# A change to a kernel

A Trainium2 kernel in raw Bass. Each change is traced through the code before it is run; then its result is given, and at the end why.

## The inputs

From the reference program:

~~~python
D_MODEL = 1024
BATCH = 1
SEQ = 256
DEPTH = 1
GRID_W = 64
NA_HEADS = 8
NA_HEAD_DIM = 64
NA_WIN_ROWS_MAX = 8
NA_WIN_COLS = 16
NA_WIDTH = NA_HEADS * NA_HEAD_DIM
MLA_HEADS = 8
MLA_Q_RANK = 256
MLA_KV_RANK = 128
MLA_NOPE_DIM = 64
MLA_ROPE_DIM = 32
MLA_V_DIM = 64
MLA_QK_DIM = MLA_NOPE_DIM + MLA_ROPE_DIM
MLA_WIDTH = MLA_HEADS * MLA_V_DIM
ROPE_THETA = 10000.0
ATTN_BLOCK = 128
IN_SPLITS = (NA_WIDTH, NA_WIDTH, NA_WIDTH, MLA_Q_RANK, MLA_KV_RANK, MLA_ROPE_DIM, D_MODEL, D_MODEL)
IN_COLS = 3 * NA_WIDTH + MLA_Q_RANK + MLA_KV_RANK + MLA_ROPE_DIM + 2 * D_MODEL
N_EXPERTS = 64
TOP_K = 8
N_GROUPS = 8
TOPK_GROUPS = 4
EXPERT_FF = 256
SHARED_FF = 256
ROUTED_SCALE = 2.5
MOE_CHUNK = 128
EPS = 1e-6
NEG_BIG = -1e30
DEPTH_2 = 2
CTX_LEN = 256
CHUNK = 128
A_HEADS = 4
A_HEAD_DIM = 128
A_W = A_HEADS * A_HEAD_DIM
B_GROUPS = 4
B_GROUP_DIM = 128
B_W = B_GROUPS * B_GROUP_DIM
AB_IN = 3 * A_W + 2 * B_W
AB_OUT = A_W + B_W
C_HEADS = 16
C_KV_HEADS = 4
C_HEAD_DIM = 64
def setup_inputs(seed=0):
    out = dict(first_inputs(seed))
    for name, value in second_inputs(seed + 1).items():
        if name != "x":
            out[name + "_2"] = value
    return out
def setup_inputs(seed=0):
    import zlib
    import numpy as np
    out = dict(_drawn_inputs(seed))
    spreads = {}
    factors = {'g_norm1': 8.0,
     'g_na_q': 8.0,
     'g_na_k': 8.0,
     'na_rpb': 8.0,
     'g_q_lat': 8.0,
     'w_uq': 3.748,
     'g_kv_lat': 8.0,
     'g_mla_q': 8.0,
     'g_mla_k': 8.0,
     'ctx_2': 4.189,
     'norm_g_2': 7.477,
     'ada_b_2': 3.0,
     'v_norm_g_2': 8.0,
     'spatial_b_2': 8.0,
     'sink_logit_2': 8.0,
     'final_g_2': 2.884}
    for name, (base, spread) in spreads.items():
        noise = np.random.default_rng([zlib.crc32(name.encode()), seed]).standard_normal(out[name].shape)
        drawn = base * np.exp(spread * noise) if base else spread * noise
        out[name] = __import__('jax').numpy.asarray(drawn.astype(out[name].dtype))
    for name, factor in factors.items():
        out[name] = (out[name] * factor).astype(out[name].dtype)
    return out
~~~

## The kernel

This version passes the check below. Parts that the changes do not touch are left out, as marked.

~~~python
from contextlib import ExitStack
import numpy as np
import concourse.bass as bass
from concourse import mybir
ALU = mybir.AluOpType
ACT = mybir.ActivationFunctionType
F32 = mybir.dt.float32
BF16 = mybir.dt.bfloat16
F32R = mybir.dt.float32r
I32 = mybir.dt.int32
U32 = mybir.dt.uint32
AXX = mybir.AxisListType.X
P = 128
D = 1024
KT = D // P
# ... lines 16 to 24 left out
SLAB = 2048
RING = 11
# ... lines 27 to 49 left out
    at, out = 0, []
# ... lines 51 to 55 left out
LATE = dict(n3=1, v=2, n4=3)
# ... lines 57 to 82 left out
AFTER_HALF = {(int(row.split(":")[0]), half): [step_of(word) for word in part.split()]
              for row in CONTEXT.split("\n") for half, part in enumerate(row.split(":")[1].split("|"))}
# ... lines 85 to 94 left out
C_WIDTHS = dict(fold=32, bones=P, fold64=64, ident=P, tri=P, iota=P, namask=64, invf=1, gtri=64,
                codes=NONE, caps=NONE, by_row=E, by_col=1, expert=1)
C2_WIDTHS = dict(dft_c=256, dft_l=2 * 256, cos2=256, sin2=256, wmask=2 * 512)
V_WIDTHS = dict(c=8, c2=16, b_ada=48, g1=8, gq=1, gk=1, gql=2, gkv=1, gmq=1, gmk=1, g2=8, ng2=16,
                b2=48, vg=4, fg=8, ebias=64, sink=16)
def offsets(widths):
    at, out = 0, {}
# ... lines 102 to 105 left out
C_AT, C_W = offsets(C_WIDTHS)
C2_AT, C2_W = offsets(C2_WIDTHS)
# ... lines 108 to 114 stand in the diff
        sems = {}
        def S(name):
            if name not in sems:
                sems[name] = ctx.enter_context(nc.semaphore(name))
            return sems[name]
        ring = sb("ring", [P, RING, SLAB])
        xT = sb("resid", [P, 2, KT, T])
        hT = sb("hT", [P, KT, 2 * T])
        cs = sb("cs", [P, C_W])
        ve = sb("ve", [P, V_W])
# ... lines 125 to 131 stand in the diff
        gs = sb("gs", [P, 8, 2])
        ones = sb("ones", [P, P])
        rstd = sb("rstd", [P, 512])
        stat = sb("stat", [P, 512])
        with nc.sbuf_tensor("halves", [P, 2, 2, 1024], F32R) as halves:
            pass
        arena = sb("arena", [P, ARENA])
        def ar(at, n, *dims, parts=P, lo=0):
            v = arena[lo:lo + parts, at:at + n]
            if len(dims) == 2:
                v = v.rearrange("p (a b) -> p a b", a=dims[0])
            if len(dims) == 3:
                v = v.rearrange("p (a b c) -> p a b c", a=dims[0], b=dims[1])
            return v
        def cc(name, a=0, b=None):
            src, at = (cs, C_AT) if name in C_AT else (cs2, C2_AT)
            lo, hi = at[name]
            if src is cs2 and lo >= DFT_W:
                src, lo, hi = cs_late, lo - DFT_W, hi - DFT_W
            return src[:, lo + a:(hi if b is None else lo + b)]
        def vv(name, a=0, b=None):
            lo, hi = V_AT[name]
            return ve[:, lo + a:(hi if b is None else lo + b)]
# ... lines 155 to 158 left out
        qm = ar(8192, 2048, 8, 256)
        km = ar(10240, 2048, 8, 256)
# ... lines 161 to 167 stand in the diff
        rope_s = ar(14592, 256)
        pr = sb("pr", [P, 2, 1024])
        pT = sb("pT", [P, 2, 1024])
        att = sb("att", [P, 4, 8])
# ... lines 172 to 181 left out
        first_slab = ar(7680, SLAB, 8, 256)
# ... lines 183 to 249 left out
        rows = ar(12792, KT * (T + 1), KT, T + 1)
# ... lines 251 to 279 left out
        def done(eng, name):
            b, n = place[name]
            eng.wait_ge(psum_done[b], n + 1)
        def bk(name):
            return bank[place[name][0]]
        def emptied(ins, name):
            ins.then_inc(psum_done[place[name][0]], 1)
# ... lines 287 to 355 left out
        def second_in(n):
            return S(f"second_in{slot_of[n]}")
# ... lines 358 to 360 left out
        slot_of = []
# ... lines 362 to 365 left out
        def new_slab(src):
            n = len(slabs)
            if src[0] == "exp" and not given:
                given.append(list(m for m in let_go if m >= n - RING))
# ... lines 370 to 373 left out
            slot_of.append(slot_of[old] if n >= RING else n)
            loads.append(sum(slot_of[m] == slot_of[n] for m in range(n + 1)))
            return n
        def ends(n, end):
            slab_end[n] = end
            let_go.append(n)
            if given:
                given[0].append(n)
        def na_head(h):
            b = 64 * (h % 2)
            return dict(q=lambda t: qk[b:b + 64, h // 2, t * P:(t + 1) * P], k=[qk[b:b + 64, 4 + h // 2, :]],
                        v=lambda j: vna[:, j, 64 * h:64 * h + 64], o=b)
        def mla_head(h):
            return dict(q=lambda t: qm[0:96, h, t * P:(t + 1) * P], k=[km[0:96, h, :]],
                        v=lambda j: vm[:, j, 64 * h:64 * h + 64], o=64 * (h % 2))
        def c_head(h):
            b, g = 64 * (h % 2), h // 8
            return dict(q=lambda t: q2[b:b + 64, h // 2, t * P:(t + 1) * P], k=[k2[b:b + 64, g, :]],
                        v=lambda j: v2[:, j, 128 * g + b:128 * g + b + 64], o=b)
        KINDS = dict(na=(8, na_head, 256), mla=(8, mla_head, 256), c=(16, c_head, 512))
# ... lines 394 to 396 left out
            return pr[:, (h % 4) // 2, 512 * (h % 2):512 * (h % 2) + 512]
        def turned_at(kind, h):
# ... lines 399 to 409 stand in the diff
                return ("first", j % 4), j // 4
            for n, (w, lo, count) in ADA_BATCHES.items():
                if w == which and lo <= j < lo + count:
                    return n, j - lo
        def batch_size(batch):
            return 2 if batch in FIRST_BATCHES else ADA_BATCHES[batch][2]
        EARLY = [("na", i) for i in range(4)] + [("mla", i) for i in range(4)]
        FIRST_FILL = [("ada2", j) for j in range(4)]
        FILL = [[("ada2", 4 + 2 * p + j) for j in range(2)] for p in range(8)]
        LAST_FILL = [("ada2", j) for j in range(20, 24)]
        loads = []
        block = ctx.enter_context(nc.Block())
        @block.tensor
        def _(pe):
# ... lines 424 to 434 left out
            def arrived(n):
                pe.wait_ge(slab_in[slot_of[n]], 16 * loads[n])
                return ring[:, slot_of[n], :]
# ... lines 438 to 440 left out
            def ada_slab(which, j):
                w, n = take_slab((which, j))
                w = w.rearrange("p (k c) -> p k c", k=8)
                batch, r = ada_batch(which, j)
                first, last = r == 0, r == batch_size(batch) - 1
                if first:
                    open_group((batch, "quarters"), 6)
                o = bk((batch, "quarters"))
                at = 15 - r if which == "ada1" else 22 - 2 * r
                for kk in range(2):
                    for g in range(4):
                        mm = mmul(o[32 * g:32 * g + 32, 0:256], (silc if which == "ada1" else silc2)[:, 4 * kk + g, at:at + 32],
                                  w[:, 4 * kk + g, :], start=first and kk == 0, stop=last and kk == 1)
                    if kk == 1:
                        if last:
                            close_group(mm, (batch, "quarters"))
                            ends(n, (batch, "quarters"))
                        else:
                            ada_reads[0] += 1
                            mm.then_inc(S("ada_read"), 1)
                            ends(n, ("ada_read", ada_reads[0]))
# ... lines 462 to 475 stand in the diff
                for t in range(2):
                    mm = mmul(o[:, 32 * t:32 * t + 32], quarters[:, t * P:(t + 1) * P], cc("fold"), start=True, stop=True)
                close_group(mm, (batch, "columns"))
# ... lines 479 to 486 left out
            def two_sums(tag, name, b, side=0):
                o = open_group(name, b)
                lo, hi = T * side, T * side + T
                pe.wait_ge(S(tag + "_part"), KT - 2)
                mmul(o[:, 0:T], ones[:], hT[:, 0, lo:hi], start=True, stop=False)
                pe.wait_ge(S(tag), KT)
                close_group(mmul(o[:, 0:T], ones[:], hT[:, KT - 1, lo:hi], start=False, stop=True), name)
            def h_tile(name, k):
                pe.wait_ge(S(name), k + 1)
            def eight(n):
                return ring[:, slot_of[n], :].rearrange("p (k c) -> p k c", k=8)
# ... lines 498 to 504 left out
            def t_tiles(tag, src, n_tiles, b, n_tok, ready=None):
# ... lines 506 to 516 left out
                ends(n, name)
# ... lines 518 to 574 left out
            def early_attention():
                ops = dict(na=pair_of_heads("na"), mla=pair_of_heads("mla"))
                def scores(p):
                    kind, i = EARLY[p]
                    ops[kind][0](i)
                def values(p):
# ... lines 581 to 587 stand in the diff
                for p, (kind, i) in enumerate(EARLY):
                    if p + 2 < len(EARLY):
# ... lines 590 to 592 left out
                    for f in FILL[p]:
                        ada_slab(*f)
# ... lines 595 to 597 left out
                ada_fold(2)
# ... lines 599 to 615 left out
            pe.wait_ge(S("constants_set"), 3)
            rms_sums("sum1", 0, 256, squared="sq1")
            pe.wait_ge(S("silu_c"), 1)
            in_at = {}
            def first_inputs(slab, t, ks):
# ... lines 621 to 627 left out
                if ks[-1] == KT - 1:
                    close_group(mm, name)
                    if t == 1:
                        ends(in_at[slab], name)
# ... lines 632 to 651 left out
            ada_fold(("first", 2))
            ada_slab("ada1", 3)
            two_ks(0, 2)
            ada_slab("ada1", 7)
            two_ks(1, 2)
            ada_fold(("first", 3))
# ... lines 658 to 664 left out
            for i in (0, 1):
                leave_to_vector(i)
# ... lines 667 to 673 left out
            ends(n, ("qk3", 1))
            _, n = take_slab(("in", 4))
            for i in (2, 3):
                leave_to_vector(i)
# ... lines 678 to 681 left out
            ends(n, ("vna0", 1))
            tok_tiles("vna1", ("in", 5), 2, [1, 2])
            for i in (4, 5):
                leave_to_vector(i)
            t_tiles("ql", ("in", 6), 2, [1, 2], 256)
            for i in (6, 7):
                leave_to_vector(i)
# ... lines 689 to 697 left out
                    mm = mmul(o[32 * g:32 * g + 32, 0:256], w[:, 4 * kk + g, P:P + 32], hT[:, 4 * kk + g, 0:256],
                              start=(kk == 0), stop=(kk == 1))
# ... lines 700 to 705 stand in the diff
            rms_sums("sum_kvl", 6, 256, tiles=1, src=lambda k: sqt[:, k, 256:512])
            done(pe, "krot4")
            o = open_group("krot", 4)
# ... lines 709 to 721 stand in the diff
            for g in range(4):
                o = open_group(("uq", g), 1 + g % 2)
                for h in range(2):
                    for k in range(2):
                        mm = mmul(o[0:96, 256 * h:256 * h + 256], w[:, k, 96 * (2 * g + h):96 * (2 * g + h) + 96],
# ... lines 727 to 732 stand in the diff
                o = open_group(("uk", g), 1 + g % 2)
                for h in range(2):
                    mm = mmul(o[0:64, 256 * h:256 * h + 256], w[:, 64 * (2 * g + h):64 * (2 * g + h) + 64],
                              lat[:, 2, :], start=True, stop=True)
                close_group(mm, ("uk", g))
            for t in range(2):
# ... lines 739 to 749 stand in the diff
                close_group(mmul(o[0:96, :], ones[0:96, 0:96], sqt[0:96, g % 2, :], start=True, stop=True), ("msum", 4 + g))
            def query_sums(g):
# ... lines 752 to 776 left out
            gate_part(5, 0, 1, range(4, KT))
            gate_part(5, 1, 2, range(0, 4))
# ... lines 779 to 786 stand in the diff
            query_sums(2)
            gate_part(6, 0, 0, range(4, KT))
            gate_part(6, 1, 7, range(0, 4))
# ... lines 790 to 797 stand in the diff
            done(pe, ("na", "o", 3))
            for half in range(2):
# ... lines 800 to 812 left out
                ends(na, ("pm", d))
                ends(nb, ("pm", d))
                if half == 0:
                    two_sums("sq3c", "sum3c", 7, side=1)
            for s in range(4):
# ... lines 818 to 827 left out
                ends(n, ("wo", 2 * s + 1))
# ... lines 829 to 831 left out
            def router(k):
                pe.wait_ge(S("rows"), k + 1)
                lo = 64 * (k % 2)
                return mmul(logits[lo:lo + 64, 0:T + 1], wr[:, k, :], rows[:, k, :], start=(k < 2), stop=(k >= KT - 2))
            for k in range(KT):
                mm = router(k)
# ... lines 838 to 953 left out
            def second_halves(ns):
                for n in ns:
                    if halved(slabs[n]):
                        before = sum(halved(slabs[i]) and slot_of[i] == slot_of[n] for i in range(n))
                        pe.wait_ge(second_in(n), 16 * before + 16)
# ... lines 959 to 1370 left out
        def _(sp):
            expert_of, early, second = {}, [], []
            def expert(r):
                if r >= E - UN:
                    return r - (E - UN)
                if r not in expert_of:
                    if not expert_of:
                        full(sp, "sum2")
                        sp.dma_start(idle_slab, slabs_d[slabs_at["ab"] + 4].rearrange("p (k c) -> p k c", k=8)).then_inc(S("idle_in"), 16)
# ... lines 1380 to 1387 left out
            def load(n):
# ... lines 1389 to 1395 left out
                if halved(src):
# ... lines 1397 to 1400 left out
                    if len(second) == len(UNITS[LAST][1]):
                        for i, at in second:
                            if room_of[i] is not None:
                                given_back(slab_end[room_of[i]])
                            sp.dma_start(ring[:, slot_of[i], 1024:2048], at[:, 1024:2048]).then_inc(second_in(i), 16)
# ... lines 1406 to 1409 left out
                if old is not None and slab_end[old] == ("pm", 7) and not early:
                    early.append(n)
                    done(sp, ("na", "s", 7))
                    sp.dma_start(keys_room[:, :], exp_d[expert(UNITS[0][1][0]), 0]).then_inc(S("early_in"), 16)
                if old is not None and slab_end[old] == ("wo", 7):
                    done(sp, ("wo", 7))
                    sp.dma_start(first_slab, slabs_d[slabs_at["ab"] + 2].rearrange("p (k c) -> p k c", k=8)).then_inc(S("first_in"), 16)
            sp.dma_start(xT[:, 0, :, :], x_d).then_inc(S("x_in"), 16)
# ... lines 1418 to 1421 left out
            with sp.If(more > 0):
                for n in spare:
                    given_back(slab_end[n])
                with sp.Fori(0, more) as m:
                    sp.wait_ge(S("more_done"), m + 1)
                    for u in range(UN):
                        r = sp.value_load(ranks[0:1, bass.ds(UN * m + u, 1)], min_val=0, max_val=E)
                        e = sp.value_load(order[0:1, bass.ds(r, 1)], min_val=0, max_val=E - 1)
                        for j in range(3):
                            for h in range(2):
                                sp.dma_start(ring[:, slot_of[spare[UN * j + u]], 1024 * h:1024 * h + 1024], exp_d[e, j, :, 1024 * h:1024 * h + 1024]).then_inc(S("more_in"), 16)
# ... lines 1433 to 1436 left out
            sp.dma_start(out_d[0, :, 0:512], outs[:, 0, 0:512]).then_inc(S("stored_left"), 16)
            sp.wait_ge(S("right_out"), 1)
            sp.dma_start(out_d[0, :, 512:1024], outs[:, 0, 512:1024]).then_inc(S("stored_left"), 16)
            sp.wait_ge(S("left_out"), 2)
            sp.dma_start(out_d[1, :, 0:512], outs[:, 1, 0:512]).then_inc(S("stored_left"), 16)
            sp.wait_ge(S("stored_left"), 48)
        @block.gpsimd
        def _(pool):
            g = nc.gpsimd
            g.memset(silc[:], 0.0).then_inc(S("constants_set"), 1)
# ... lines 1447 to 1455 stand in the diff
                if h == 2:
# ... lines 1457 to 1465 left out
                for t in range(TT):
                    r = braw[:, h, :]
                    rev = bass.AP(r.tensor, r.offset + 62 * (1 - t) + 63, [list(r.ap[0]), [31, 4], [-1, 64]])
                    m = cc("namask")
                    mb = bass.AP(m.tensor, m.offset, [list(m.ap[0]), [0, 4], [1, 64]])
                    g.tensor_tensor(bmask[:, h % 2, 256 * t:256 * t + 256].rearrange("p (a b) -> p a b", a=4),
                                    rev, mb, ALU.add).then_inc(S("bias_made"), 1)
            def partial_sums(tag, side=0):
                lo, hi = T * side, T * side + T
                for k in range(1, KT - 1):
# ... lines 1476 to 1478 left out
                    g.tensor_tensor(hT[:, 0, lo:hi], hT[:, 0, lo:hi], hT[:, k, lo:hi], ALU.add).then_inc(S(tag + "_part"), 1)
# ... lines 1480 to 1487 left out
            pool.dma_start(cs2, consts2_d[:, 0:DFT_W]).then_inc(S("const2_in"), 16)
            pool.dma_start(spat_bias, consts2_d[:, C2_W:C2_W + 512]).then_inc(S("const2_in"), 16)
            pool.dma_start(spat, spat_d).then_inc(S("const2_in"), 16)
            def add_quarters(i):
                room_free(pool, i)
                pool.wait_ge(slab_in[slot_of[fast_slab[i]]], 16 * loads[fast_slab[i]])
# ... lines 1494 to 1506 left out
            pool.dma_start(cs_late, consts2_d[:, DFT_W:C2_W]).then_inc(S("late_in"), 16)
# ... lines 1508 to 1513 left out
            for k in range(KT):
                g.tensor_scalar(gdiag[:, k, :], cc("ident"), vv("fg", k, k + 1), None, ALU.mult).then_inc(S("gain_diag"), 1)
            partial_sums("sq5")
        @block.scalar
        def _(act):
            a = nc.scalar
            steps = [0]
            def link(ins):
                steps[0] += 1
                ins.then_inc(S("act_step"), 1)
                act.wait_ge(S("act_step"), steps[0])
            act.dma_start(ve[:, 0:V_EARLY], vecs_d[:, 0:V_EARLY]).then_inc(S("vec_in"), 16)
            act.dma_start(cs[:, 0:C_EARLY], consts_d[:, 0:C_EARLY]).then_inc(S("fold_in"), 16)
            act.wait_ge(S("vec_in"), 16)
            act.wait_ge(S("constants_set"), 2)
            a.activation(silc[:, :, 15], vv("c"), ACT.Silu)
            a.activation(silc2[:, :, 22:24], vv("c2").rearrange("p (a b) -> p a b", a=8), ACT.Silu).then_inc(S("silu_c"), 1)
            act.wait_ge(S("x_in"), 16)
            for k in range(KT):
# ... lines 1533 to 1539 stand in the diff
            def root(n, src, tag, cols, parts=P):
                which = "late" if tag in LATE else tag
                act.wait_ge(S(which + "_ms"), LATE.get(tag, n))
                a.activation(src[0:parts, 0:cols], src[0:parts, 0:cols], ACT.Sqrt).then_inc(S(which + "_rt"), 1)
# ... lines 1544 to 1552 left out
            for i in range(4):
                ada_quarters(("first", i))
                if i == 3:
# ... lines 1556 to 1561 stand in the diff
                src = bass.AP(rpb_d.tensor, (5 - r) * 31 - 48, [[1, 64], [15 * 31, 8], [1, RUN]])
                act.dma_start(braw[64 * r:64 * r + 64, :, :], src).then_inc(S("bias_in"), 16)
            for s in range(4):
                for t in range(2):
                    j = 2 * s + t
                    full(act, (f"qk{s}", t))
                    if j >= 2:
# ... lines 1569 to 1574 stand in the diff
            for s in range(2):
                for t in range(2):
# ... lines 1577 to 1592 left out
            act.dma_start(xT[:, 1, :, :], ctx_d).then_inc(S("ctx_in"), 16)
            def gate_tiles(s):
                for t in range(2):
                    full(act, (f"gt{s}", t))
                    emptied(a.activation(sgate[:, 2 * s + t, :], bk((f"gt{s}", t))[:, 0:256], ACT.Sigmoid), (f"gt{s}", t))
            gate_tiles(0)
# ... lines 1599 to 1607 left out
            for s in (1, 2, 3):
                gate_tiles(s)
# ... lines 1610 to 1615 left out
            gate_tiles(4)
# ... lines 1617 to 1619 left out
                squares_of(km, gg)
            for gg in (0, 1):
# ... lines 1622 to 1627 stand in the diff
                squares_of(qm, gg)
            gate_tiles(6)
            full(act, "mq_sums")
# ... lines 1631 to 1637 stand in the diff
                    act.wait_ge(S(kind + "_negmax"), h + 1)
                    if kind == "c":
                        a.activation(att[:, h % 4, 6:8], att[:, h % 4, 2:4], ACT.Exp, bias=vv("sink", h, h + 1))
                    if kind == "mla":
                        full(act, ("na", "t", h + 4, 0) if h < 4 else ("mla", "t", h - 4, 0))
                    for t in range(TT):
                        o = probs(kind, h)[:, nk * t:nk * t + nk]
                        src = bk((kind, "s", h))[:, 256 * t:256 * t + 256] if kind == "mla" else o
                        ins = a.activation(o, src, ACT.Exp, bias=att[:, h % 4, 2 + t:3 + t],
                                           scale=rq[:, 2 * h + t:2 * h + t + 1] if kind == "mla" else 1.0,
                                           accum_out=att[:, h % 4, 4 + t:5 + t])
# ... lines 1649 to 1659 left out
            for p in range(8):
# ... lines 1661 to 1663 left out
                if p == 3:
                    ada_quarters(2)
                if p == 6:
                    act.dma_start(wr, router_d).then_inc(S("router_in"), 16)
# ... lines 1668 to 1676 left out
            emptied(a.activation(row_rms[:, :], bk("row_sums")[:, 0:TT], ACT.Sqrt, bias=last_ms[:, 2:3], scale=1.0 / D), "row_sums")
            load_table(ACT.Sigmoid)
            def first_part(g):
                full(act, ("tk", g))
                a.activation(halves[:, 0, g // 2, 512 * (g % 2):512 * (g % 2) + 512], bk(("tk", g))[:, :], ACT.Copy,
                             scale=row_rms[:, g // 2:g // 2 + 1]).then_inc(S("part_a"), 1)
# ... lines 1683 to 1689 left out
            for k in range(KT):
                act.wait_ge(S("h3c_scaled"), k + 1)
                v = hT[:, k, T:2 * T]
                a.activation(v, v, ACT.Identity, bias=mod2[:, k, 1:2], scale=gs[:, k, 1:2]).then_inc(S("h3c"), 1)
            act.wait_ge(S("n2_ms"), 1)
            a.activation(rstd[:, T:2 * T], rstd[:, T:2 * T], ACT.Sqrt).then_inc(S("n2_rt"), 1)
            def shared_silu(t):
                done(act, ("shg", t))
                a.activation(shg[:, t, :], shg[:, t, :], ACT.Silu, bias=shifted[:, t:t + 1]).then_inc(S("shg_made"), 1)
# ... lines 1699 to 1729 left out
            def unit(m):
# ... lines 1731 to 1733 left out
                a.activation(sgt, bk(("gu", m))[:, 0:FF], ACT.Silu).then_inc(S("silu_made"), 1)
# ... lines 1735 to 1745 left out
            def more_tokens(m):
# ... lines 1747 to 1753 left out
                a.activation(sgt, bank[5][:, 0:FF], ACT.Silu).then_inc(S("more_on_scalar"), 1)
# ... lines 1755 to 1785 left out
            def through_silu(i):
                done(act, ("L", i))
                at = fast_out(i)[2]
                a.activation(at, at, ACT.Silu).then_inc(S("silu_rest"), 1)
# ... lines 1790 to 1846 left out
            act.wait_ge(S("constants_set"), 4)
            for t in range(TT):
                full(act, ("sum5", t))
                a.activation(last_ms[:, t:t + 1], bk(("sum5", t))[:, 0:1], ACT.Sqrt, bias=last_ms[:, 2:3], scale=1.0 / D).then_inc(S("n5_rt"), 1)
            act.wait_ge(S("n5_inverted"), 1)
            for t in range(TT):
                full(act, ("rows", t, 1))
                a.activation(outs[:, t, 512:1024], bk(("rows", t, 1))[:, :], ACT.Copy, scale=last_ms[:, t:t + 1]).then_inc(S("right_out"), 1)
            act.wait_ge(S("right_out"), 2)
            act.dma_start(out_d[1, :, 512:1024], outs[:, 1, 512:1024]).then_inc(S("stored_right"), 16)
            act.wait_ge(S("stored_right"), 16)
        @block.vector
        def _(dve):
# ... lines 1860 to 1862 left out
            def link(ins):
                steps[0] += 1
                ins.then_inc(S("dve_step"), 1)
                dve.wait_ge(S("dve_step"), steps[0])
# ... lines 1867 to 1869 left out
            def bc(ap, *dims):
                return bass.AP(ap.tensor, ap.offset, [list(ap.ap[0])] + [list(d) for d in dims])
            def ada(batch):
                full(dve, (batch, "columns"))
                o = bk((batch, "columns"))
                if batch in FIRST_BATCHES:
                    i = 2 * batch[1]
                    emptied(v.tensor_tensor(bc(mod1[:, i:i + 2], [8, 2], [1, 2]), bc(o[:, :], [1, 2], [32, 2]),
                                            bc(vv("b_ada", i, i + 2), [8, 2], [1, 2]), ALU.add), (batch, "columns"))
                    done(dve, (batch, "columns"))
                    link(v.scalar_tensor_tensor(out=gs[:, i:i + 2, 0], in0=mod1[:, 8 + i:10 + i], scalar=1.0, in1=vv("g1", i, i + 2),
# ... lines 1881 to 1897 stand in the diff
                emptied(v.tensor_scalar(rstd[:, to:to + T], bk(name)[:, 0:T], 1.0 / D, EPS, ALU.mult, ALU.add), name)
                done(dve, name)
                signal(("late" if tag in LATE else tag) + "_ms")
            def invert(tag, side=0):
                dve.wait_ge(S(("late" if tag in LATE else tag) + "_rt"), LATE.get(tag, 1))
                r = rstd[:, T * side:T * side + T]
                link(v.reciprocal(r, r))
            def scale(tag, k, side=0):
# ... lines 1906 to 1908 left out
            def gains(layer, side):
                link(v.scalar_tensor_tensor(out=gs[:, :, side], in0=mod2[:, 24 * layer + 8:24 * layer + 16, side], scalar=1.0,
                                            in1=vv("ng2", 8 * layer, 8 * layer + 8), op0=ALU.add, op1=ALU.mult))
# ... lines 1912 to 1914 left out
            for i in range(4):
                ada(("first", i))
                scale("h1", 2 * i)
                scale("h1", 2 * i + 1)
# ... lines 1919 to 1935 left out
            v.tensor_scalar(co, an, LIM, -LIM, ALU.min, ALU.max).then_inc(S("angle"), 1)
# ... lines 1937 to 1951 stand in the diff
                                        1.0 / 64, EPS, ALU.mult, ALU.add), ("qkn", j))
                for i in ((), (0, 1), (), (2,), (), (3,), (), (4, 5))[j]:
                    weigh_slab(i)
            for i in (6, 7):
                weigh_slab(i)
# ... lines 1957 to 1966 left out
            for t in range(2):
                done(dve, ("ql", t))
                v.scalar_tensor_tensor(out=lat[:, t, :], in0=lat[:, t, :], scalar=vv("gql", t, t + 1), in1=stat[:, 0:256],
                                       op0=ALU.mult, op1=ALU.mult).then_inc(S("qln"), 1)
            done(dve, "kvl")
            v.scalar_tensor_tensor(out=lat[:, 2, :], in0=lat[:, 2, :], scalar=vv("gkv"), in1=stat[:, 256:512],
                                   op0=ALU.mult, op1=ALU.mult).then_inc(S("kvn"), 1)
            link(v.tensor_scalar(gqs, vv("gq"), 0.125, None, ALU.mult))
            for i in (8, 9):
                weigh_slab(i)
# ... lines 1977 to 1979 left out
            for j in range(8):
                done(dve, (f"qk{j // 2}", j % 2))
# ... lines 1982 to 1987 stand in the diff
                for t in range(TT):
# ... lines 1989 to 2007 left out
            for gg in range(4):
                dve.wait_ge(S("q_turned"), gg + 1)
                t2 = turned(gg).rearrange("p (a b) -> p a b", a=2)
                link(v.tensor_tensor(t2, t2, bc(rope_s[64:96, :], [0, 2], [1, 256]), ALU.mult))
# ... lines 2012 to 2014 left out
            for gg in range(4):
                done(dve, ("uk", gg))
                for h in range(2):
                    last = v.tensor_copy(km[64:96, 2 * gg + h, :], lat[64:96, 3, :])
# ... lines 2019 to 2025 stand in the diff
                emptied(v.tensor_scalar(mean_of(gg), bk(("msum", 4 + gg))[0:96, :].rearrange("p (a b) -> p a b", a=2),
# ... lines 2027 to 2030 left out
            link(v.tensor_tensor(rq[0:96, 32:33], vv("gmq")[0:96, :], vv("gmk")[0:96, :], ALU.mult))
# ... lines 2032 to 2042 left out
            def na_scores(h):
# ... lines 2044 to 2047 left out
                for t in range(TT):
                    last = v.tensor_tensor_reduce(out=probs("na", h)[:, 256 * t:256 * t + 256], in0=bk(("na", "s", h))[:, 256 * t:256 * t + 256],
                                                  in1=bmask[:, h % 2, 256 * t:256 * t + 256], scale=1.0, scalar=NEG,
                                                  op0=ALU.add, op1=ALU.max, accum_out=att[:, h % 4, t:t + 1])
# ... lines 2052 to 2061 left out
                    (na_scores if kind == "na" else mla_scores)(h)
            def rows_out(p):
# ... lines 2064 to 2070 stand in the diff
                    if kind == "na":
                        dve.wait_ge(S("na_exp"), h + 1)
# ... lines 2073 to 2077 left out
                if p + 2 < len(EARLY):
                    maxima(p + 2)
# ... lines 2080 to 2086 stand in the diff
                t1, t2 = sqt[:, d % 2, 0:256], sqt[:, d % 2, 256:512]
                emptied(v.tensor_tensor(t1, bk(("pn", d))[:, 0:256], sgate[:, d, :], ALU.mult), ("pn", d))
# ... lines 2089 to 2094 left out
            done(dve, (2, "columns"))
# ... lines 2096 to 2098 left out
            def residual(name, d, lo, hi, gate, src=None):
                at = xT[:, lo // T, d, lo % T:lo % T + hi - lo]
                return v.scalar_tensor_tensor(out=at, in0=bk(name)[:, 0:hi - lo] if src is None else src, scalar=gate,
                                              in1=at, op0=ALU.mult, op1=ALU.add)
            v.scalar_tensor_tensor(out=gs[:, :, 0], in0=mod1[:, 32:40], scalar=1.0, in1=vv("g2"), op0=ALU.add, op1=ALU.mult)
            link(v.tensor_copy(rows[:, :, T], mod1[:, 24:32]))
            for d in range(8):
                full(dve, ("wo", d))
                emptied(residual(("wo", d), d, 0, 256, mod1[:, 16 + d:17 + d]), ("wo", d))
                done(dve, ("wo", d))
                v.tensor_scalar(rows[:, d, 0:T], xT[:, 0, d, :], gs[:, d, 0:1], None, ALU.mult).then_inc(S("rows"), 1)
# ... lines 2110 to 2126 left out
            link(v.tensor_tensor(sel, lg, bc(vv("ebias"), [0, 2], [1, 64]), ALU.add))
# ... lines 2128 to 2132 left out
            for t in range(TT):
                a0 = bc(gsc[:, t, :], [0, 8], [1, 8])
# ... lines 2135 to 2464 left out
            def spatial(h):
# ... lines 2466 to 2525 left out
            def c_scores(h):
# ... lines 2527 to 2537 left out
                v.tensor_scalar(a[:, 2:4], a[:, 0:2], vv("sink", h, h + 1), -1.0, ALU.max, ALU.mult).then_inc(S("c_negmax"), 1)
# ... lines 2539 to 2585 left out
            for t in range(TT):
                full(dve, ("rows", t, 0))
                v.tensor_scalar(outs[:, t, 0:512], bk(("rows", t, 0))[:, :], last_ms[:, t:t + 1], None, ALU.mult).then_inc(S("left_out"), 1)
SLAB_COUNTS = dict(ada1=24, ada2=24, uq=1, ukv=1, pna=2, pmla=2, out=4, shg=1, shu=1, shd=1, ab=10, oab=4, cin=10, oc=4)
# ... lines 2590 to 2594 left out
def shape_constants():
    c, c2 = np.zeros((P, C_W), np.float64), np.zeros((P, C2_W), np.float64)
    def put(name, a):
        to, (lo, hi) = (c, C_AT[name]) if name in C_AT else (c2, C2_AT[name])
# ... lines 2599 to 2616 left out
    row, col = np.repeat(np.arange(4), 64), np.tile(np.arange(64), 4)
# ... lines 2618 to 2627 left out
    put("invf", np.concatenate([np.zeros(64), -inv, inv])[:, None])
    g = np.arange(8)
    put("gtri", np.broadcast_to((g[None, :] < g[:, None]).reshape(1, 64), (P, 64)))
# ... lines 2631 to 2635 left out
    put("caps", np.broadcast_to((cap[None, :] + SLOTS * np.arange(ROUNDS)[:, None]).reshape(1, -1), (P, NONE)))
# ... lines 2637 to 2641 left out
def kernel(**inputs):
# ... lines 2643 to 2645 left out
    def cols(a):
        return a.reshape(-1, P).T
    def rows(a):
        return np.broadcast_to(a.reshape(1, -1), (P, a.size))
    def pad96(a):
        return np.pad(a, (0, P - a.size))[:, None]
    c2 = np.stack([cols(x["c_2"][0]), cols(x["c_ctx_2"])], 2).reshape(P, 16)
    vec = dict(c=cols(x["c"][0]), c2=c2, b_ada=cols(x["b_ada"][0]), g1=cols(x["g_norm1"][0]),
               gq=np.tile(x["g_na_q"][0], 2)[:, None], gk=np.tile(x["g_na_k"][0], 2)[:, None],
               gql=cols(x["g_q_lat"][0]), gkv=cols(x["g_kv_lat"][0]), gmq=pad96(x["g_mla_q"][0]), gmk=pad96(x["g_mla_k"][0]),
               g2=cols(x["g_norm2"][0]), ng2=cols(x["norm_g_2"]), b2=cols(x["ada_b_2"]), vg=cols(x["v_norm_g_2"][0]),
               fg=cols(x["final_g_2"]), ebias=rows(x["e_bias"][0]))
    order = np.array([8 * (j // 8) + 4 * (j % 2) + (j % 8) // 2 for j in range(16)])
    vec["sink"] = rows(x["sink_logit_2"][0][order])
    vecs = np.concatenate([vec[k] for k in V_WIDTHS], 1)
    by_feature = lambda a: a.reshape(T, 8, P).transpose(2, 1, 0)
    def slab8(w):
        return w.reshape(8, P, -1, 256).transpose(2, 1, 0, 3).reshape(-1, P, SLAB)
    def slabk(w, k):
        w = w.reshape(k, P, -1, SLAB // k).transpose(2, 1, 0, 3)
        return w.reshape(-1, P, SLAB)
    w_in = np.pad(x["w_in"][0], ((0, 0), (0, 96)))
    w_in = np.concatenate([w_in[:, :1952], w_in[:, 4000:], w_in[:, 1952:4000]], 1)
    ukv = x["w_ukv"][0].reshape(P, 8, 2, 64).transpose(0, 2, 1, 3).reshape(P, 1024)
    ab = x["w_in_ab_2"][0]
    ab = np.concatenate([ab[:, 512:1024], ab[:, 1536:2048], ab[:, 2048:2560], ab[:, :512], ab[:, 1024:1536]], 1)
    cin = x["w_in_c_2"][0]
# ... lines 2673 to 2679 stand in the diff
                shg=slab8(x["w_sh_gate"][0]), shu=slab8(x["w_sh_up"][0]), shd=slabk(x["w_sh_down"][0], 2),
                ab=slab8(ab), oab=slab8(x["w_out_ab_2"][0]), cin=slab8(cin), oc=slab8(oc))
    part["in"] = slab8(w_in)
    stream = np.concatenate([part[k] for k in SLAB_COUNTS], 0)
    gu = np.stack([x["w_exp_gate"][0], x["w_exp_up"][0]], 2).reshape(E, 2, 4, P, 2 * FF)
    gu = gu.transpose(0, 1, 3, 2, 4).reshape(E, 2, P, SLAB)
    dn = x["w_exp_down"][0].reshape(E, 2, P, 2, D // 2).transpose(0, 2, 3, 1, 4).reshape(E, 1, P, SLAB)
    experts = np.concatenate([gu, dn], 1)
    consts, consts2 = shape_constants()
    consts2 = np.concatenate([consts2, rows(x["spatial_b_2"][0])], 1)
    arrays = dict(
# ... lines 2691 to 2701 stand in the diff
~~~

## The check

Each version is built for the chip and then run in the instruction-level simulator with its race detector on. The run must end, and the outputs must be finite and agree with the reference within bounds. A version can fail by a data race, a semaphore race, a deadlock, NaN or inf, wrong values, a read of memory that it has not written, or a refusal by the build. The simulator fills memory that was never written with NaN and refuses most reads of bytes that still belong to an earlier tile.

## Change 1, to the kernel above

~~~diff
--- before.py
+++ after.py
@@ -108,7 +108,7 @@
 DFT_W = C2_AT["cos2"][0]
 V_AT, V_W = offsets(V_WIDTHS)
 V_EARLY, C_EARLY = V_AT["g1"][1], C_AT["bones"][1]
-def build(nc, x_d, ctx_d, consts_d, consts2_d, vecs_d, pos_d, rpb_d, spat_d, router_d, slabs_d, exp_d, out_d):
+def build(nc, x_d, ctx_d, consts_d, consts2_d, vecs_d, pos_d, rpb_d, spat_d, router_d, crow_d, slabs_d, exp_d, out_d):
     with ExitStack() as ctx:
         def sb(name, shape, dt=F32):
             return ctx.enter_context(nc.sbuf_tensor(name, shape, dt))
@@ -125,7 +125,6 @@
         conds = sb("conds", [P, 8 * 47 + 8 * 54])
         silc = conds[:, 0:8 * 47].rearrange("p (a b) -> p a b", a=8)
         silc2 = conds[:, 8 * 47:8 * 47 + 8 * 54].rearrange("p (a b) -> p a b", a=8)
-        one_row = sb("one_row", [P, 47])
         quarters = sb("quarters", [P, 256])
         mod1 = sb("mod1", [P, 48])
         mod2 = sb("mod2", [P, 48, 2])
@@ -161,7 +160,8 @@
         vm = ar(12288, 1024, 2, 512)
         yT = qk
         angles = ar(3072, 5 * 256, 5, 256)
-        side_sums = ar(5120, 3072, 12, 256)
+        products = ar(6144, 1024).bitcast(BF16).rearrange("p (a b) -> p a b", a=2)
+        c_row = ar(7168, 1024)
         merged = qm
         sqt = ar(13312, 1024, 2, 512)
         rope_c = ar(14336, 256)
@@ -399,11 +399,9 @@
             if kind == "c":
                 return (pT if h % 4 < 2 else pr)[:, h % 2, :]
             return pT[:, h % 2, 512 * (h % 4 // 2):512 * (h % 4 // 2) + 512]
-        GATE_FILL = [[("ada1", 8)], [], [("ada1", 21)], [("ada1", 22)], [], [], [], [("ada1", 23)]]
-        SIDE = list(range(9, 21))
-        SIDE_SUMS = {1: range(0, 4), 2: range(4, 6), 3: range(6, 8), 5: range(8, 10), 6: range(10, 12)}
+        SIDE = list(range(8, 24))
         side_slabs = []
-        ADA_BATCHES = {1: ("ada1", 8, 16), 2: ("ada2", 0, 12), 3: ("ada2", 12, 12)}
+        ADA_BATCHES = {2: ("ada2", 0, 12), 3: ("ada2", 12, 12)}
         FIRST_BATCHES = [("first", i) for i in range(4)]
         def ada_batch(which, j):
             if which == "ada1" and j < 8:
@@ -462,14 +460,8 @@
             ada_reads = [0]
             def leave_to_vector(i):
                 n = new_slab(("ada1", SIDE[i]))
-                ends(n, ("ada_side", i + 1))
+                ends(n, ("ada_side", 2 * i + 2))
                 side_slabs.append(n)
-            def side_sum(i):
-                batch, r = ada_batch("ada1", SIDE[i])
-                o = bk((batch, "quarters"))
-                pe.wait_ge(S("ada_side"), i + 1)
-                g = i % 4
-                mmul(o[32 * g:32 * g + 32, 0:256], one_row[:, 15 - r:47 - r], side_sums[:, i, :], start=False, stop=False)
             def ada_fold(batch, b=7):
                 done(pe, (batch, "quarters"))
                 o = open_group((batch, "columns"), b)
@@ -581,7 +573,6 @@
                     kind, i = EARLY[p]
                     ops[kind][2](i)
                 scores(0)
-                ada_fold(1, 3)
                 scores(1)
                 for f in FIRST_FILL:
                     ada_slab(*f)
@@ -700,6 +691,7 @@
             close_group(mm, "krot4")
             ends(n, "krot4")
             leave_to_vector(8)
+            leave_to_vector(9)
             pe.wait_ge(S("sq_ql"), 2)
             rms_sums("sum_ql", 5, 256, tiles=2, src=lambda k: sqt[:, k, 0:256])
             pe.wait_ge(S("sq_kvl"), 1)
@@ -709,13 +701,8 @@
             close_group(mmul(o[64:96, 0:256], cc("fold"), lat[:, 3, :], start=True, stop=True), "krot")
             def gate_tiles(s):
                 t_tiles(f"gt{s}", ("in", 8 + s), 2, [1, 2], 256)
-                for f in GATE_FILL[s]:
-                    ada_slab(*f)
-                for i in SIDE_SUMS.get(s, ()):
-                    side_sum(i)
-            pe.wait_ge(S("constants_set"), 7)
             gate_tiles(0)
-            leave_to_vector(9)
+            leave_to_vector(10)
             pe.wait_ge(S("qln"), 2)
             w, n = take_slab(("uq", 0))
             w = w[:, 0:1536].rearrange("p (k c) -> p k c", k=2)
@@ -727,6 +714,7 @@
                                   lat[:, k, :], start=(k == 0), stop=(k == 1))
                 close_group(mm, ("uq", g))
             ends(n, ("uq", 3))
+            leave_to_vector(11)
             pe.wait_ge(S("kvn"), 1)
             w, n = take_slab(("ukv", 0))
             for g in range(4):
@@ -739,11 +727,14 @@
                 o = open_group(("uv", t), 1 + t % 2)
                 close_group(mmul(o[:, :], lat[:, 2, t * P:(t + 1) * P], w[:, 512:1024], start=True, stop=True), ("uv", t))
             ends(n, ("uv", 1))
-            leave_to_vector(10)
+            leave_to_vector(12)
             gate_tiles(1)
-            leave_to_vector(11)
-            for s in (2, 3, 4):
-                gate_tiles(s)
+            leave_to_vector(13)
+            gate_tiles(2)
+            leave_to_vector(14)
+            gate_tiles(3)
+            leave_to_vector(15)
+            gate_tiles(4)
             def key_sums(g):
                 pe.wait_ge(S("sq_m"), g + 1)
                 o = open_group(("msum", 4 + g), 4 + g % 2)
@@ -779,8 +770,6 @@
             query_sums(0)
             gate_part(5, 1, 2, range(4, KT))
             ends(gate_slab[5], ("gt5", 1))
-            for i in SIDE_SUMS[5]:
-                side_sum(i)
             query_sums(1)
             gate_slab[6] = take_slab(("in", 14))[1]
             gate_part(6, 0, 0, range(0, 4))
@@ -790,8 +779,6 @@
             query_sums(3)
             gate_part(6, 1, 7, range(4, KT))
             ends(gate_slab[6], ("gt6", 1))
-            for i in SIDE_SUMS[6]:
-                side_sum(i)
             gate_tiles(7)
             pe.wait_ge(S("qk_ready"), 8)
             early_attention()
@@ -1447,9 +1434,6 @@
             g.memset(silc2[:], 0.0).then_inc(S("constants_set"), 1)
             g.memset(ones[:], 1.0).then_inc(S("constants_set"), 1)
             g.memset(last_ms[:, 2:3], EPS).then_inc(S("constants_set"), 1)
-            g.memset(one_row[:, 0:15], 0.0).then_inc(S("constants_set"), 1)
-            g.memset(one_row[:, 16:47], 0.0).then_inc(S("constants_set"), 1)
-            g.memset(one_row[:, 15:16], 1.0).then_inc(S("constants_set"), 1)
             pool.wait_ge(S("const_in"), 48)
             pool.wait_ge(S("bias_in"), 32)
             for h in range(8):
@@ -1533,7 +1517,7 @@
                 a.activation(hT[:, k, 0:256], xT[:, 0, k, :], ACT.Square).then_inc(S("sq1"), 1)
             def ada_quarters(batch):
                 full(act, (batch, "quarters"))
-                before = dict(zip(FIRST_BATCHES[1:] + [1, 2, 3], FIRST_BATCHES + [1, 2])).get(batch)
+                before = dict(zip(FIRST_BATCHES[1:] + [2, 3], FIRST_BATCHES + [2])).get(batch)
                 if before:
                     full(act, (before, "columns"))
                 emptied(a.copy(quarters[:], bk((batch, "quarters"))[:, 0:256]), (batch, "quarters"))
@@ -1556,6 +1540,7 @@
                     act.dma_start(cs[:, C_EARLY:C_W], consts_d[:, C_EARLY:C_W]).then_inc(S("const_in"), 16)
                     act.dma_start(stat[0:96, 0:256].bitcast(I32), pos_d).then_inc(S("const_in"), 16)
                     act.dma_start(ve[:, V_EARLY:V_W], vecs_d[:, V_EARLY:V_W]).then_inc(S("const_in"), 16)
+                    act.dma_start(c_row, crow_d).then_inc(S("vec_in"), 16)
                 for k in (2 * i, 2 * i + 1):
                     shift("h1", k, mod1[:, k:k + 1])
             for r in range(2):
@@ -1569,6 +1554,9 @@
                         full(act, ("qkn", j - 2))
                     a.activation(sqt[:, j % 2, 0:256], bk((f"qk{s}", t))[:, 0:256], ACT.Square).then_inc(S("sq_qk"), 1)
                     emptied(a.copy(qk[:, j, :], bk((f"qk{s}", t))[:, 0:256]), (f"qk{s}", t))
+                if s == 0:
+                    act.wait_ge(S("vec_in"), 32)
+                    a.activation(c_row, c_row, ACT.Silu).then_inc(S("silu_c"), 1)
             act.wait_ge(S("angle"), 1)
             a.activation(rope_s[0:96, :], angles[0:96, 3, :], ACT.Sin)
             a.activation(rope_c[0:96, :], angles[0:96, 4, :], ACT.Sin).then_inc(S("rope_tab"), 1)
@@ -1622,6 +1610,7 @@
                 full(act, ("msum", 6 + gg))
                 squares_of(qm, gg)
             root(1, pT[:, :, :].rearrange("p a b -> p (a b)"), "mk", 2048, 96)
+            act.wait_ge(S("ada_side"), 2 * len(SIDE))
             gate_tiles(5)
             for gg in (2, 3):
                 act.wait_ge(S("mq_read"), gg - 1)
@@ -1631,7 +1620,6 @@
             act.wait_ge(S("constants_set"), 4)
             emptied(a.activation(rq[:, 0:16], bk("mq_sums")[:, 0:16], ACT.Sqrt, bias=last_ms[:, 2:3], scale=1.0 / 96), "mq_sums")
             gate_tiles(7)
-            ada_quarters(1)
             def exponents(kind, i):
                 nk = KINDS[kind][2]
                 for h in (2 * i, 2 * i + 1):
@@ -1881,17 +1869,12 @@
                                                 op0=ALU.add, op1=ALU.mult))
                     return
                 which, lo, count = ADA_BATCHES[batch]
-                if which == "ada1":
-                    m = mod1[:, 2 * lo:2 * lo + 2 * count].rearrange("p (a b) -> p a b", b=2)
-                    b = vv("b_ada", 2 * lo, 2 * lo + 2 * count).rearrange("p (a b) -> p a b", b=2)
-                    emptied(v.tensor_tensor(m, bc(o[:, :], [1, count], [32, 2]), b, ALU.add), (batch, "columns"))
-                else:
-                    for t in range(2):
-                        m = mod2[:, 2 * lo:2 * lo + 2 * count, :].rearrange("p (a b) c -> p a b c", b=2)[:, :, t, :]
-                        b = vv("b2", 2 * lo + t, 2 * lo + t + 1)
-                        last = v.tensor_tensor(m, bc(o[:, 32 * t:32 * t + 32], [2, count], [1, 2]),
-                                               bc(b, [2, count], [0, 2]), ALU.add)
-                    emptied(last, (batch, "columns"))
+                for t in range(2):
+                    m = mod2[:, 2 * lo:2 * lo + 2 * count, :].rearrange("p (a b) c -> p a b c", b=2)[:, :, t, :]
+                    b = vv("b2", 2 * lo + t, 2 * lo + t + 1)
+                    last = v.tensor_tensor(m, bc(o[:, 32 * t:32 * t + 32], [2, count], [1, 2]),
+                                           bc(b, [2, count], [0, 2]), ALU.add)
+                emptied(last, (batch, "columns"))
             def mean(tag, name, side=0, at=None):
                 full(dve, name)
                 to = T * (side if at is None else at)
@@ -1937,15 +1920,19 @@
             def weigh_slab(i):
                 n = side_slabs[i]
                 dve.wait_ge(slab_in[slot_of[n]], 16 * loads[n])
-                w = ring[:, slot_of[n], :].rearrange("p (k c) -> p k c", k=8)
-                at = side_sums[:, i, :]
-                link(v.tensor_scalar(at, w[:, 0, :], silc[:, 0, 15:16], None, ALU.mult))
-                for k in range(1, KT):
-                    last = v.scalar_tensor_tensor(out=at, in0=w[:, k, :], scalar=silc[:, k, 15:16], in1=at, op0=ALU.mult, op1=ALU.add)
-                    if k < KT - 1:
-                        link(last)
-                last.then_inc(S("ada_side"), 1)
-            dve.wait_ge(S("silu_c"), 1)
+                for t in range(2):
+                    j = 2 * SIDE[i] + t
+                    n_before = 2 * i + t
+                    if i < 12:
+                        at = t
+                        if n_before >= 2:
+                            dve.wait_ge(S("ada_side"), n_before - 1)
+                    else:
+                        at = 1
+                        dve.wait_ge(S("ada_side"), n_before)
+                    v.tensor_tensor_reduce(out=products[:, at, :], in0=ring[:, slot_of[n], 1024 * t:1024 * t + 1024], in1=c_row, scale=1.0,
+                                                  scalar=vv("b_ada", j, j + 1), op0=ALU.mult, op1=ALU.add, accum_out=mod1[:, j:j + 1]).then_inc(S("ada_side"), 1)
+            dve.wait_ge(S("silu_c"), 2)
             for j in range(8):
                 full(dve, ("qkn", j))
                 emptied(v.tensor_scalar(pr[:, j // 4, 256 * (j % 4):256 * (j % 4) + 256], bk(("qkn", j))[:, 0:256],
@@ -1982,6 +1969,8 @@
                 g = gqs if j < 4 else vv("gk")
                 v.scalar_tensor_tensor(out=qk[:, j, :], in0=qk[:, j, :], scalar=g, in1=prf[:, 256 * j:256 * j + 256],
                                        op0=ALU.mult, op1=ALU.mult).then_inc(S("qk_ready"), 1)
+            for i in (10, 11):
+                weigh_slab(i)
             def normalise(kind, h, nk):
                 mx = att[:, h % 4, :]
                 link(v.reciprocal(mx[:, 4:6], mx[:, 4:6]))
@@ -2019,7 +2008,7 @@
                 last.then_inc(S("m_in"), 1)
             def mean_of(gg):
                 return pT[0:96, gg // 2, 512 * (gg % 2):512 * (gg % 2) + 512].rearrange("p (a b) -> p a b", a=2)
-            for i in (10, 11):
+            for i in (12, 13, 14, 15):
                 weigh_slab(i)
             for gg in range(4):
                 full(dve, ("msum", 4 + gg))
@@ -2064,7 +2053,6 @@
                 kind, i = EARLY[p]
                 pair_out(kind, i, yT[:, p, :])
             maxima(0)
-            ada(1)
             maxima(1)
             for p, (kind, i) in enumerate(EARLY):
                 for h in (2 * i, 2 * i + 1):
@@ -2080,7 +2068,7 @@
             rows_out(6)
             rows_out(7)
             ada(2)
-            done(dve, (1, "columns"))
+            dve.wait_ge(S("ada_side"), 2 * len(SIDE))
             for d in range(8):
                 full(dve, ("pn", d))
                 full(dve, ("pm", d))
@@ -2673,7 +2661,10 @@
     by_head = lambda w: w.reshape(1024, 16, 64)[:, order].reshape(1024, 1024)
     cin = np.concatenate([cin[:, 1024:1536], by_head(cin[:, :1024]), by_head(cin[:, 1536:])], 1)
     oc = x["w_out_c_2"][0].reshape(16, 64, 1024)[order].reshape(1024, 1024)
-    part = dict(ada1=slab8(x["w_ada"][0]), ada2=np.concatenate([slab8(x["ada_w_2"][0]), slab8(x["ada_w_2"][1])]),
+    def by_output(w):
+        return w.reshape(D, -1, 2, P).transpose(1, 3, 2, 0).reshape(-1, P, SLAB)
+    ada = x["w_ada"][0]
+    part = dict(ada1=np.concatenate([slab8(ada[:, :2048]), by_output(ada[:, 2048:])]), ada2=np.concatenate([slab8(x["ada_w_2"][0]), slab8(x["ada_w_2"][1])]),
                 uq=np.pad(x["w_uq"][0].reshape(2, P, 768).transpose(1, 0, 2).reshape(1, P, 1536), ((0, 0), (0, 0), (0, 512))),
                 ukv=np.pad(ukv, ((0, 0), (0, 1024)))[None],
                 pna=slabk(x["w_proj_na"][0], 4), pmla=slabk(x["w_proj_mla"][0], 4), out=slab8(x["w_out"][0]),
@@ -2691,11 +2682,11 @@
         x=by_feature(x["x"][0]), ctx=by_feature(x["ctx_2"][0]), consts=consts, consts2=consts2, vecs=vecs, positions=np.broadcast_to(x["positions"], (96, T)),
         rpb=x["na_rpb"][0][:, :, ::-1],
         spatial=x["spatial_w_2"][0].transpose(2, 0, 1), router=x["w_router"][0].reshape(8, P, E).transpose(1, 0, 2),
-        stream=stream, experts=experts)
+        c_row=rows(x["c"][0]), stream=stream, experts=experts)
     arrays = {k: np.ascontiguousarray(v) for k, v in arrays.items()}
     nc = bacc.Bacc("TRN2", target_bir_lowering=False, num_devices=1, dynamic_dma_scratch_size=2048)
     t = {k: nc.dram_tensor(k, v.shape, mybir.dt.from_np(v.dtype), kind="ExternalInput").ap() for k, v in arrays.items()}
     out = nc.dram_tensor("out", (TT, P, D), F32, kind="ExternalOutput").ap()
-    build(nc, t["x"], t["ctx"], t["consts"], t["consts2"], t["vecs"], t["positions"], t["rpb"], t["spatial"], t["router"], t["stream"], t["experts"], out)
+    build(nc, t["x"], t["ctx"], t["consts"], t["consts2"], t["vecs"], t["positions"], t["rpb"], t["spatial"], t["router"], t["c_row"], t["stream"], t["experts"], out)
     r = run(nc, [arrays], core_ids=[0])
     return r.results[0]["out"].reshape(1, T, D)
~~~

### Trace

1. Hunks in order:
- `build` takes `crow_d`; the `one_row` tensor goes.
- Arena: `side_sums` (5120..8192) goes; `products` (6144..7168, as bf16 [P, 2, 1024]) and `c_row` (7168..8192) come.
- `SIDE` becomes slabs 8..23; `GATE_FILL`, `SIDE_SUMS` and batch 1 go.
- PE: slabs end at `("ada_side", 2 * i + 2)`; `side_sum`, `ada_fold(1, 3)` and the wait `constants_set` 7 go; `leave_to_vector(9)` to `(15)` are placed anew.
- Pool: three memsets of `one_row` go.
- Act: the `before` map changes; a DMA of `c_row` on `vec_in`, an in-place Silu on `silu_c` and a wait for `ada_side` 32 before `gate_tiles(5)` come; `ada_quarters(1)` goes.
- DVE: `weigh_slab` becomes two `tensor_tensor_reduce` per slab into `mod1`; calls are placed anew; `ada(1)` and its final wait go.
- Host: `by_output` layout and the `c_row` array.

2. Layout. `by_output(ada[:, 2048:])` turns [1024, 4096] into [k, 16, 2, 128], then [s, p, t, k], then 16 slabs of [128, 2048]. Column 1024·t + k of slab s holds the weight from input k to output (2s+t)·128+p. The first 8 slabs come from `slab8(ada[:, :2048])`, so the total is 24, as `SLAB_COUNTS` says. DVE reads `1024 * t:1024 * t + 1024` against `c_row`, whose element k is c[k] on every partition. With i=0: j=16, 17; i=7: j=30, 31; i=15: j=46, 47. Output feature 128·j+p matches `cols` for `b_ada`. All 32 columns after the first 16 are written once.

3. Arithmetic and operands. The attention code uses the same instruction with `scalar=NEG` and `op1=ALU.max`, so scalar is the starting value; here it starts from the bias and adds. The scalar is a [P, 1] fp32 operand, of a kind VectorE can read. The stream output is bf16, but `accum_out=mod1[:, j:j + 1]` is fp32, and the stream output is never read. The Trainium skill's VectorE page gives fp32 internal compute, which supports an unrounded sum. The Trainium skill does not say how a builder treats a bf16 stream beside an fp32 accumulator; some doubt remains. Sizes: 1024 fp32 words are 2048 bf16, split 2 × 1024. SBUF use shrinks.

4. Who fills `c_row` before DVE reads it? Act issues the DMA at i == 3, waits `vec_in` 32, applies Silu and raises `silu_c` to 2; DVE waits for 2. Could the second `vec_in` increment satisfy a wait meant for the first? Act issues it only after its own `vec_in` 16 wait, so the first is complete. Both `silu_c` increments are on ScalarE, in order, and PE asks for 1, still meaning silc and silc2. For a cycle: act reaches the Silu after `qk0` t=0, 1, where j < 2 and no `qkn` wait applies. DVE is then needed only for the earlier h1 work. No cycle.

5. `ada_side` inside DVE. i=0: no waits, numbers 0 and 1 go to halves 0 and 1. i=1, t=0: waits for 1, so number 0 is complete before half 0 is reused; t=1 waits for 2. i=11, t=1: n_before 23 waits for 22. i=12, t=0: waits for 24, t=1 for 25, both on half 1. i=15, t=1 waits for 31. Final count: 32, which act and DVE await. Each wait is already reachable from earlier instructions of the same engine.

6. Slot reuse. Slab i ends at 2i+2, exactly its second reduction. Can DVE stall on a slab SP cannot load? The sequence there is L8, L9, in8, L10, uq, L11, ukv, L12, in9, L13, in10, L14, in11, L15, in12. Eleven back, L11 needs roughly L4 or L5, and L15 roughly L8 or L9. Those were weighed before the calls for 10 and 12. L14 needs about in7, a group finished before `qln` work closes. The lines choosing `old` are left out, but the sequence has no forward dependence: weighing 10, 11 needs no PE work that awaits later DVE work in the printed lines.

7. Arena overlap. The base of `sgate` is left out. The old schedule hints at 4096: old sums 4, 5 would lie under gate 4 and were read at gate 2; sums 6, 7 under gate 5 and read at gate 3; 8, 9 under gate 6 and read after gate 5; 10, 11 under gate 7 and read after gate 6. On that base, tiles 8, 9 (gate 4) are `products` half 0, tiles 10, 11 half 1, tiles 12..15 `c_row`. Gates 5, 6, 7 follow act's wait for 32, which closes half 1 and `c_row`.

8. Half 0 is the sharp place: is gate 4 after weigh 11, whose t=0 writes half 0? The ring alone gives in12's room from about L10, count 22, not 23. Act has six left-out lines between gates 3 and 4. `m_in` is raised by DVE in the `uk` loop, after `for i in (10, 11)` and before 12..15. The change to half 1 begins exactly at 12, which fits an act wait on `m_in` in those lines before gate 4. The printed lines neither prove nor refute it, so no race is shown.

9. Removed work. `constants_set` now ends at 4; the visible waits are 2, 3, 3, 4. Batch 1 disappears from PE, act and DVE together. The map pairs first 1..3 with first 0..2, 2 with first 3, and 3 with 2, so `quarters` is still guarded. The silc row width still serves 15-r for r = 0, 1.

10. Readers of the new `mod1` columns: DVE waits 32 before the `pn` loop, ahead of `gs` from 32:40, `rows` from 24:32 and gate 16+d. The automatic DRAIN after each DVE op is no fence, but this semaphore wait is. The early `c_row` write at 7168 is earlier than old sums 8..11; no printed tensor of that time overlaps it (`angles` ends at 4352, `qm` starts at 8192).

11. Weighing: layout, counts, slots and removals close. Remaining risks are half 0 of `products` against gate 4 and builder acceptance of the bf16 stream. The riskiest access is the i=11 reduction into half 0; the line that appears to close it is the `m_in` increment behind `for i in (10, 11)`, and for half 1 act's `ada_side` wait. The forecast is a pass.

Verdict before the run: it passes the check (chance of passing: 75 in 100).

### Result

The version passed the check. It also gave the right result on a Trainium2 chip.

## Why change 1 passed

A near version failed with a data race:

~~~text
RaceCondition: Single-core race (core 0)
WRITE(arena) without proper synchronization with prior op WRITE(arena) which is DVE instruction #35, but this WRITE is only synchronized with DVE instructions through #31.
Prior Instruction I-9089 : DVE TENSOR_TENSOR_REDUCE wait:S[slab_in1]>=32 out=[dt.bfloat16@arena_set+13312:[[29696, 128], [1, 1024]], dt.float32@mod1_set+16:[[48, 128], [1, 1]]] in=[dt.float32@ring_set+2048:[[22528, 128], [1, 1024]], dt.float32@arena_set+7168:[[14848, 128], [1, 1024]], dt.float32@ve_set+40:[[251, 128], [1, 1]], 1] isa_opcode=174 verify=True op_name=TENSOR_TENSOR_REDUCE rd1_en=True subdim=0 shape=CustomDveShape.TTSS imm2=0.0 row=1 perf_max=0 stateful=False 
[cut]
~~~

From that version to this one (the hunks that bear on the fault; 3 others are left out):

~~~diff
--- before.py
+++ after.py
@@ -161,5 +161,5 @@
         yT = qk
         angles = ar(3072, 5 * 256, 5, 256)
-        products = ar(6656, 512).bitcast(BF16)
+        products = ar(6144, 1024).bitcast(BF16).rearrange("p (a b) -> p a b", a=2)
         c_row = ar(7168, 1024)
         merged = qm
@@ -1923,7 +1923,14 @@
                 for t in range(2):
                     j = 2 * SIDE[i] + t
-                    last = v.tensor_tensor_reduce(out=products, in0=ring[:, slot_of[n], 1024 * t:1024 * t + 1024], in1=c_row, scale=1.0,
-                                                  scalar=vv("b_ada", j, j + 1), op0=ALU.mult, op1=ALU.add, accum_out=mod1[:, j:j + 1])
-                last.then_inc(S("ada_side"), 1)
+                    n_before = 2 * i + t
+                    if i < 12:
+                        at = t
+                        if n_before >= 2:
+                            dve.wait_ge(S("ada_side"), n_before - 1)
+                    else:
+                        at = 1
+                        dve.wait_ge(S("ada_side"), n_before)
+                    v.tensor_tensor_reduce(out=products[:, at, :], in0=ring[:, slot_of[n], 1024 * t:1024 * t + 1024], in1=c_row, scale=1.0,
+                                                  scalar=vv("b_ada", j, j + 1), op0=ALU.mult, op1=ALU.add, accum_out=mod1[:, j:j + 1]).then_inc(S("ada_side"), 1)
             dve.wait_ge(S("silu_c"), 2)
             for j in range(8):
~~~

The easiest place to break is the unread output of each `tensor_tensor_reduce`. VectorE's queue is in order, but the checker wants an overlapping write ordered by a wait or an explicit drain: the message reports two writes of `arena` without proper synchronization. The Trainium skill's VectorE page warns only of same-engine read-after-write.

The near version sent every product to one `products` buffer. The message names I-9089, whose `arena_set+13312` in bf16 is fp32 word 6656, that buffer's start, and whose `mod1_set+16` makes it the first reduction of slab i=0. It is instruction #35, while the later write was synchronized only through #31. The message is cut, so the partner is not named; likely it is the t=1 reduction, which followed with no wait.

Here `out=products[:, at, :]` uses two halves, every reduction carries `.then_inc(S("ada_side"), 1)`, and `dve.wait_ge(S("ada_side"), n_before - 1)` makes reduction n wait for n-2, the last user of its half. From i=12 on, `at = 1` and the wait for `n_before` orders each reduction after all earlier ones.

The message concerns scratch values that nothing reads; whether the near version would go wrong on a chip was not run.

The trace in hindsight. The forecast was right. Step 5 decided it; its waits 1, 2, 22, 24, 25 and 31 recount correctly.

Step 6 is false in "L14 needs about in7": eleven loads back from L14 is L8. "L15 roughly L8 or L9" is false too: the count gives in8. Both counts take `old` as eleven back, and the lines choosing it are left out.

Step 9 is false in "the visible waits are 2, 3, 3, 4": the printed waits are 2, 3, 4, 4.

Steps 7 and 8 rested on a guessed `sgate` base and an unseen `m_in` wait. The pass settles that the build accepts the bf16 stream beside the fp32 accumulator and that no race was reported for half 0; it does not show which line orders half 0 against gate 4.

To carry over. When a reduction's unwanted elementwise output goes to a shared scratch buffer, check that each write is ordered by a wait or an explicit drain after the previous write of the same bytes, even on one VectorE queue and even if nothing reads them.
